# A change to a kernel

A Trainium2 kernel in raw Bass for eight cores. Each change is traced through the code before it is run; then its result is given, and at the end why.

## The inputs

From the reference program:

~~~python
D_MODEL = 1024
BATCH = 2
SEQ = 8192
DEPTH = 2
DEC_BATCH = 16
DEC_SEQ = 2048
PAST_LEN = 128
POOL_WIDTH = D_MODEL
N_POOL_GROUPS = 4
POOL_GROUP = POOL_WIDTH // N_POOL_GROUPS
POOL_WINDOWS = (2, 4, 8, 16)
CONV_WIDTH = D_MODEL
CONV_K = 3
IN_COLS = POOL_WIDTH + 3 * CONV_WIDTH + 2 * D_MODEL
FFN_HIDDEN = ((8 * D_MODEL // 3 + 255) // 256) * 256
EPS = 1e-6
kernel_name = "hybrid_pool_shortconv_encoder"
def setup_inputs(seed: int = 0) -> dict:
    key = jax.random.key(seed)
    ks = jax.random.split(key, 16)
    f32 = jnp.float32
    x_prompt = jax.random.normal(ks[0], (BATCH, SEQ, D_MODEL), f32)
    x_sample = jax.random.normal(ks[1], (DEC_BATCH, DEC_SEQ, D_MODEL), f32)
    w_in = jax.random.normal(ks[2], (DEPTH, D_MODEL, IN_COLS), f32) * D_MODEL ** -0.5
    pool_w = jax.random.normal(ks[3], (DEPTH, N_POOL_GROUPS, POOL_GROUP, POOL_GROUP), f32) * POOL_GROUP ** -0.5
    pool_scale = 1.0 + 0.1 * jax.random.normal(ks[4], (DEPTH, POOL_WIDTH), f32)
    conv_w = jax.random.normal(ks[5], (DEPTH, CONV_K, CONV_WIDTH), f32) * CONV_K ** -0.5
    w_out = jax.random.normal(ks[6], (DEPTH, D_MODEL, D_MODEL), f32) * D_MODEL ** -0.5
    w_ffn_gate = jax.random.normal(ks[7], (DEPTH, D_MODEL, FFN_HIDDEN), f32) * D_MODEL ** -0.5
    w_ffn_up = jax.random.normal(ks[8], (DEPTH, D_MODEL, FFN_HIDDEN), f32) * D_MODEL ** -0.5
    w_ffn_down = jax.random.normal(ks[9], (DEPTH, FFN_HIDDEN, D_MODEL), f32) * FFN_HIDDEN ** -0.5
    g_pre_mix = 1.0 + 0.05 * jax.random.normal(ks[10], (DEPTH, D_MODEL), f32)
    g_post_mix = 1.0 + 0.05 * jax.random.normal(ks[11], (DEPTH, D_MODEL), f32)
    g_pre_ffn = 1.0 + 0.05 * jax.random.normal(ks[12], (DEPTH, D_MODEL), f32)
    g_post_ffn = 1.0 + 0.05 * jax.random.normal(ks[13], (DEPTH, D_MODEL), f32)
    return {"x_prompt": x_prompt, "x_sample": x_sample, "w_in": w_in, "pool_w": pool_w,
            "pool_scale": pool_scale, "conv_w": conv_w, "w_out": w_out, "w_ffn_gate": w_ffn_gate,
            "w_ffn_up": w_ffn_up, "w_ffn_down": w_ffn_down, "g_pre_mix": g_pre_mix,
            "g_post_mix": g_post_mix, "g_pre_ffn": g_pre_ffn, "g_post_ffn": g_post_ffn}
~~~

## The kernel

This version passes the check below. Parts that the changes do not touch are left out, as marked.

~~~python
import collections
import contextlib
import numpy as np
import concourse.bass as bass
import concourse.mybir as mybir
from concourse.bass_utils import run_bass_kernel_spmd
F32 = mybir.dt.float32
F16 = mybir.dt.float16
BF16 = mybir.dt.bfloat16
AF = mybir.ActivationFunctionType
ALU = mybir.AluOpType
AX = mybir.AxisListType
NCORES = 8
D = 1024
KC = 8
JC = 22
DEPTH = 2
SEQ_S = 2048
HB = 26
WMAX = 768
WB = HB + WMAX + 8
NS = 8
NBMAX = 6
WIN = (2, 4, 8, 16)
EPS = 1e-6
ROWS_IN = (2 * SEQ_S + SEQ_S + 64, 2 * SEQ_S + SEQ_S + 32)
ROWS_OUT = (ROWS_IN[1], 3 * SEQ_S)
NCONST = 64 + 64 + 64 + 2
COL_SCALE, COL_TAP = 0, 8
COL_EDGE_S, COL_EDGE_P, COL_MASK = 64, 128, 192
SEC_POOL, SEC_B, SEC_C, SEC_V, SEC_GA, SEC_GB = 0, 1, 2, 3, 4, 5
IN_UNITS = ((SEC_V, SEC_C), (SEC_GB, SEC_B), (SEC_POOL, SEC_GA))
U, CV, TA, GB = 0, 1, 2, 3
# ... lines 34 to 54 left out
TILES = all_tiles()
N = len(TILES)
def blocks(width):
    return [(a, min(128, width - a)) for a in range(0, width, 128)]
FOLD_TILES = (2, 3, 4, 5)
def unit_size(kind, i):
    return 1024 if kind[0] == "d" and i == 5 else 2048
def unit_place(kind, i):
    return {"in": 0, "gu": 24, "out": 0, "d0": 4, "d1": 10}[kind] + i
def keep_tile(l, kind, i):
    return l * N // 2 + (1, 2, 2, 3, 3, 4)[(unit_place(kind, i) + (0 if kind in ("in", "gu") else 46)) % 6]
def all_units():
    out = []
    for n in range(-1, N):
        if n + 1 < N:
            out += [("in", n + 1, i) for i in range(24)]
        if n >= 0:
            out += [("gu", n, j) for j in range(JC)]
        if n + 1 < N:
            out += [("out", n + 1, i) for i in range(4)]
        if n >= 0:
            out += [("d0", n, i) for i in range(6)] + [("d1", n, i) for i in range(6)]
    return out
class Count:
    def __init__(self, seen):
        self.n = 0
        self.at_event = {}
        self.seen = seen
        self.sem = None
    def tick(self, event, by=1):
        self.n += by
        self.at_event[event] = self.n
        return by
    def also(self, event):
        self.at_event[event] = self.n
    def at(self, event):
        return self.seen.get(event, 1)
def build_once(seen):
    nc = bass.Bass("TRN2", target_bir_lowering=False)
    xin = nc.dram_tensor("xin", [ROWS_IN[0], D], F32, kind="ExternalInput").ap()
    cst = nc.dram_tensor("cst", [DEPTH, 128, NCONST], F32, kind="ExternalInput").ap()
    gains = nc.dram_tensor("gains", [DEPTH, 4, 128, D], F32, kind="ExternalInput").ap()
    w_in = nc.dram_tensor("w_in", [DEPTH, 24, 2, 128, 1024], F32, kind="ExternalInput").ap()
    w_pt = nc.dram_tensor("w_pt", [DEPTH, 4, 128, 2048], F32, kind="ExternalInput").ap()
    w_pw = nc.dram_tensor("w_pw", [DEPTH, 4, 128, 512], F32, kind="ExternalInput").ap()
    w_out = nc.dram_tensor("w_out", [DEPTH, 4, 128, 2048], F32, kind="ExternalInput").ap()
    w_gu = nc.dram_tensor("w_gu", [DEPTH, JC, 128, 2048], F32, kind="ExternalInput").ap()
    w_d = nc.dram_tensor("w_d", [DEPTH, 2, 6, 128, 2048], F32, kind="ExternalInput").ap()
    yout = nc.dram_tensor("yout", [ROWS_OUT[1], D], F32, kind="ExternalOutput").ap()
    x1 = nc.dram_tensor("x1", [ROWS_OUT[0], D], F32).ap()
    xmid = nc.dram_tensor("xmid", [DEPTH, ROWS_OUT[0], D], F32).ap()
    w_f16 = nc.dram_tensor("w_f16", [DEPTH, 46, 128, 2048], F16).ap()
    w_bf16 = nc.dram_tensor("w_bf16", [DEPTH, 16, 128, 2048], BF16).ap()
# ... lines 108 to 110 left out
    om_order, ht_order, xr_order = [], [], []
    def count(n, kind):
        return len(blocks(TILES[n].w if kind == "h" else TILES[n].fw))
    for n in (0, 1):
        ht_order += [("h", n, b) for b in range(count(n, "h"))]
    for n in range(-1, N + 1):
        if 1 <= n:
            om_order += [("d", n - 1, b) for b in range(count(n - 1, "d"))]
            xr_order += [("d", n - 1, b) for b in range(count(n - 1, "d"))]
        if 0 <= n < N - 2:
            ht_order += [("h", n + 2, b) for b in range(count(n + 2, "h"))]
        if n + 1 < N:
            om_order += [("out", n + 1, b) for b in range(count(n + 1, "out"))]
            xr_order += [("out", n + 1, b) for b in range(count(n + 1, "out"))]
            ht_order += [("f", n + 1, b) for b in range(count(n + 1, "f"))]
    om_no = {x: i for i, x in enumerate(om_order)}
    ht_no = {x: i for i, x in enumerate(ht_order)}
    xr_no = {x: i for i, x in enumerate(xr_order)}
    names = ["pe_done", "act_done", "dve_done", "pool_done", "consts"]
    names += [f"slot_loaded{i}" for i in range(NS)] + [f"{k}{i}" for k in ("fold_loaded", "fold_stored") for i in range(2)]
    names += [f"slot_stored{i}" for i in range(NS)]
    names += [f"{k}{b}" for k in ("xs_loaded", "h_turned", "f_turned") for b in range(NBMAX)]
    names += [f"gains_loaded{i}" for i in range(4)]
    names += [f"{k}{b}" for k in ("xr_loaded", "om_stored") for b in range(3)]
    sig = {n: Count(seen.get(n, {})) for n in names}
    group_order = seen.get("group_order", [])
    new_group_order = []
    pair_no = seen.get("pair_no", {})
    new_pair_no = {}
    with contextlib.ExitStack() as es:
        def sb(name, shape, dt):
            return es.enter_context(nc.sbuf_tensor(name, shape, dt))
        h_t = sb("h_t", [128, KC, WMAX], F16)
        f_t = sb("f_t", [128, KC, WMAX], F16)
        m_t = sb("m_t", [128, KC, WMAX], BF16)
        hid = sb("hid", [128, JC, WMAX], BF16)
# ... lines 147 to 161 left out
        mhalf = sb("mhalf", [128, 1], F32)
        first_sum = sb("first_sum", [128, 2], F32)
        pairs = [es.enter_context(nc.psum_tensor(f"pair{i}", [128, 1024], F32)) for i in range(4)]
        for n in names:
            sig[n].sem = es.enter_context(nc.semaphore(n))
        pe_done, act_done, dve_done, pool_done, consts = (sig[n] for n in names[:5])
        gains_loaded = [sig[f"gains_loaded{i}"] for i in range(4)]
        slot_stored = [sig[f"slot_stored{i}"] for i in range(NS)]
        slot_loaded = [sig[f"slot_loaded{i}"] for i in range(NS)]
        fold_loaded, fold_stored = ([sig[f"{k}{i}"] for i in range(2)] for k in ("fold_loaded", "fold_stored"))
        xs_loaded, h_turned, f_turned = ([sig[f"{k}{b}"] for b in range(NBMAX)]
                                         for k in ("xs_loaded", "h_turned", "f_turned"))
        xr_loaded, om_stored = ([sig[f"{k}{b}"] for b in range(3)] for k in ("xr_loaded", "om_stored"))
        def kept(l, kind, i, nel=None):
            nel = nel or unit_size(kind, i)
            return (w_f16 if kind in ("in", "gu") else w_bf16)[l, unit_place(kind, i)][:, 0:nel]
        o1 = hid[:, 0:8, :].rearrange("p a b -> p (a b)").bitcast(F32).rearrange("p (a b) -> p a b", a=NBMAX)
        def in_slot(s, kind, nel):
            return (slot16(s) if kind in ("in", "gu") else slots[s])[:, 0:nel]
        def slot16(i):
            return slots[i][:, :].bitcast(F16)
        def halves(ap, w):
            return ap[:, :].rearrange("p (a b) -> p a b", a=2)[:, :, 0:w // 2]
        def flat(ap, w):
            return ap.rearrange("p (a b) -> p a b", a=2)
        def pair_of(event):
            return pairs[pair_no.get(event, 0)]
        def col0(t):
            return HB + t.in_off
        def from16(n, kind, i):
            return n > keep_tile(TILES[n].layer, kind, i)
        def keeps(n, kind, i):
            return n == keep_tile(TILES[n].layer, kind, i)
        def x_buf(n, b):
            return xs[b % 2] if n > 0 else (xs + xr + om)[b]
        def scratch(q):
            j = 8 * (q % 2) if q < 4 else 14
            both = hid[:, j:j + 8, :].rearrange("p a b -> p (a b)").bitcast(F16)
            return both[:, 0:2048], both[:, 2048:2560], both[:, 2560:4608]
        def tensor_program(e):
            def open_pair(event):
                k = len(new_group_order)
                new_group_order.append(event)
                new_pair_no[event] = k % 4
                if k >= 4 and group_order:
                    before = group_order[k - 4]
                    if before[0] in ("V", "gb", "u", "ga", "g", "fold"):
                        e.wait_ge(act_done.sem, act_done.at(("read", before)))
                    if before[0] in ("C", "B", "out", "up", "d0", "d1"):
                        e.wait_ge(dve_done.sem, dve_done.at(("read", before)))
                return pairs[k % 4]
            def unit(kind, n, i):
                u = unit_no[(kind, n, i)]
                e.wait_ge(slot_loaded[u % NS].sem, slot_loaded[u % NS].at(u))
                return u % NS
            def used(kind, n, i):
                pe_done.also(("used", unit_no[(kind, n, i)]))
            def project(event, w, rhs, width):
                p = open_pair(event)
                hw = width // 2
                for k in range(KC):
                    for a in range(2):
                        i = e.matmul(p[:, a * 512:a * 512 + hw], lhsT=w[:, k * 128:k * 128 + 128],
                                     rhs=rhs[:, k, a * hw:a * hw + hw], start=(k == 0), stop=(k == KC - 1))
                i.then_inc(pe_done.sem, pe_done.tick(event))
            def fold(q):
                e.wait_ge(fold_loaded[q % 2].sem, fold_loaded[q % 2].at(q))
                for hf in range(2):
                    p = open_pair(("fold", q, hf))
                    for i4 in range(4):
                        for uc in range(2):
                            k = hf * 4 + i4
                            i = e.matmul(p[:, i4 * 256:i4 * 256 + 256],
                                         lhsT=scratch(q)[0][:, uc * 1024 + k * 128:uc * 1024 + k * 128 + 128],
                                         rhs=scratch(q)[1][:, uc * 256:uc * 256 + 256],
                                         start=(uc == 0), stop=(uc == 1))
                    i.then_inc(pe_done.sem, pe_done.tick(("fold", q, hf)))
            def down(kind, n):
                bl = blocks(TILES[n].fw)
                ps = []
                for us in ((0,), (1,), (2,), (3, 4, 5)):
                    for u in us:
                        unit(kind, n, u)
                    for b, (a, nr) in enumerate(bl):
# ... lines 246 to 252 left out
                        if us[-1] == 5:
                            i.then_inc(pe_done.sem, pe_done.tick((kind, n, "block", b)))
                    if us[-1] < 5:
                        i.then_inc(pe_done.sem, pe_done.tick((kind, n, "part", us[0])))
                    for u in us:
                        used(kind, n, u)
            fold(0)
            fold(1)
            def mixer(n):
                t = TILES[n]
                for b in range(len(blocks(t.w))):
                    e.wait_ge(h_turned[b].sem, h_turned[b].at(n))
                for c in range(KC):
                    for i, names2 in enumerate((("V", "C"), ("gb", "B"), ("u", "ga"))):
                        s = unit("in", n, 3 * c + i)
                        for a in range(2):
                            project((names2[a], n, c), slot16(s)[:, a * 1024:a * 1024 + 1024], h_t, t.w)
                        used("in", n, 3 * c + i)
                    if n == 0 and c < 2:
                        fold(c + 2)
                    if n in FOLD_TILES and c == 3:
                        fold(4 + n - FOLD_TILES[0])
            def gate_up(n):
                t = TILES[n]
                for b in range(len(blocks(t.fw))):
                    e.wait_ge(f_turned[b].sem, f_turned[b].at(n))
                for j in range(JC):
                    s = unit("gu", n, j)
                    project(("g", n, j), slot16(s)[:, 0:1024], f_t, t.fw)
                    project(("up", n, j), slot16(s)[:, 1024:2048], f_t, t.fw)
                    used("gu", n, j)
            def mixer_out(n):
                e.wait_ge(pool_done.sem, pool_done.at(("m", n, KC - 1)))
                for b, (a, nr) in enumerate(blocks(TILES[n].fw)):
                    p = open_pair(("out", n, b))
                    for k in range(KC):
# ... lines 289 to 291 left out
                        for hf in range(2):
                            i = e.matmul(p[0:nr, hf * 512:hf * 512 + 512], lhsT=m_t[:, k, a:a + nr],
                                         rhs=slots[s][:, (k % 2) * 1024 + hf * 512:(k % 2) * 1024 + hf * 512 + 512],
                                         start=(k == 0), stop=(k == KC - 1))
                    i.then_inc(pe_done.sem, pe_done.tick(("out", n, b)))
                for i in range(4):
                    used("out", n, i)
            for n in range(-1, N):
# ... lines 300 to 305 left out
                if n >= 0:
                    e.wait_ge(dve_done.sem, dve_done.at(("hid", n, JC - 1)))
                    down("d0", n)
                    down("d1", n)
        def scalar_program(e):
            e.preload_act_table_set("silu_and_others")
            squares = []
            def square_sum(src, nr, kind, b, event):
                k = len(squares)
                squares.append(event)
                if k >= 1:
                    e.wait_ge(act_done.sem, act_done.at(squares[k - 1]))
                e.activation(out=junk[0:nr, 0:src.shape[-1]], in_=src, func=AF.Square,
                             accum_out=ssq[0:nr, kind, b:b + 1]).then_inc(act_done.sem, act_done.tick(event))
            def norm1_squares(n, b):
                nr = blocks(TILES[n].w)[b][1]
                e.wait_ge(xs_loaded[b].sem, xs_loaded[b].at(n))
                if n > 0:
                    e.wait_ge(pool_done.sem, pool_done.at(("r", 0, n - 1, b)))
                square_sum(x_buf(n, b)[0:nr, :], nr, 0, b, ("ss", 0, n, b))
            def mid_squares(n, b):
                nr = blocks(TILES[n].fw)[b][1]
                e.wait_ge(dve_done.sem, dve_done.at(("xm", n, b)))
                square_sum(om[om_no[("out", n, b)] % 3][0:nr, :], nr, 2, b, ("ss", 2, n, b))
            for l in range(DEPTH):
                e.wait_ge(consts.sem, 32)
            def fold_copy(q):
                for hf in range(2):
                    e.wait_ge(pe_done.sem, pe_done.at(("fold", q, hf)))
                    if q >= 2:
                        e.wait_ge(fold_stored[q % 2].sem, fold_stored[q % 2].at(q - 2))
                    e.activation(out=scratch(q)[2][:, hf * 1024:hf * 1024 + 1024], in_=pair_of(("fold", q, hf))[:, :],
                                 func=AF.Copy).then_inc(act_done.sem, act_done.tick(("read", ("fold", q, hf))))
            def keep_weights(kind, n, i):
                if keeps(n, kind, i):
                    u = unit_no[(kind, n, i)]
                    s = u % NS
                    e.wait_ge(slot_loaded[s].sem, slot_loaded[s].at(u))
                    e.dma_start(out=kept(TILES[n].layer, kind, i), in_=in_slot(s, kind, unit_size(kind, i))).then_inc(
                        slot_stored[s].sem, slot_stored[s].tick(u, 16))
            for b in range(len(blocks(TILES[0].w))):
                norm1_squares(0, b)
            fold_copy(0)
            fold_copy(1)
            def mixer(n):
                t = TILES[n]
                for c in range(KC):
                    buf = mix[c % 2]
                    e.wait_ge(pool_done.sem, pool_done.at(("histin", n, c)))
                    for what, kind in (("V", CV), ("gb", GB), ("u", U), ("ga", TA)):
                        dst = flat(buf[:, kind, HB:HB + t.w], t.w)
                        src = halves(pair_of((what, n, c)), t.w)
                        e.wait_ge(pe_done.sem, pe_done.at((what, n, c)))
                        if what == "V":
                            i = e.activation(out=dst, in_=src, func=AF.Copy)
                        elif what == "u":
                            i = e.activation(out=dst, in_=src, func=AF.Copy, scale=cs[t.layer][:, COL_SCALE + c:COL_SCALE + c + 1])
                        else:
                            i = e.activation(out=dst, in_=src, func=AF.Tanh, scale=0.5)
                        i.then_inc(act_done.sem, act_done.tick(("read", (what, n, c))))
                    for i in range(3):
                        keep_weights("in", n, 3 * c + i)
                    if n == 0 and c < 2:
                        fold_copy(c + 2)
                    if n in FOLD_TILES and c == 3:
                        fold_copy(4 + n - FOLD_TILES[0])
                    if n == 0 and c >= 5:
                        norm1_squares(1, c - 5)
            def gate_up(n):
                t = TILES[n]
                for j in range(JC):
                    e.wait_ge(pe_done.sem, pe_done.at(("g", n, j)))
                    if j >= 4:
                        e.wait_ge(dve_done.sem, dve_done.at(("hid", n, j - 4)))
                    elif n + 1 < N and j % 2 == 0:
                        e.wait_ge(pool_done.sem, pool_done.at(("m", n + 1, 6 + j // 2)))
                    e.activation(out=flat(tmp[j % 4][:, 0:t.fw], t.fw), in_=halves(pair_of(("g", n, j)), t.fw),
                                 func=AF.Silu).then_inc(act_done.sem, act_done.tick(("read", ("g", n, j))))
                    keep_weights("gu", n, j)
                    if n + 2 < N and j % 3 == 1 and j // 3 < count(n + 2, "h"):
                        norm1_squares(n + 2, j // 3)
            def mixer_out(n):
                for i in range(4):
                    keep_weights("out", n, i)
                bl = blocks(TILES[n].fw)
                for b, (a, nr) in enumerate(bl):
                    e.wait_ge(pe_done.sem, pe_done.at(("out", n, b)))
                    square_sum(pair_of(("out", n, b))[0:nr, :], nr, 1, b, ("ss", 1, n, b))
                    if b >= 2:
                        mid_squares(n, b - 2)
                for b in range(len(bl) - 2, len(bl)):
                    mid_squares(n, b)
            def down(half, n):
                for i in range(6):
                    keep_weights(f"d{half}", n, i)
                for b, (a, nr) in enumerate(blocks(TILES[n].fw)):
                    e.wait_ge(dve_done.sem, dve_done.at((f"o{half}", n, b)))
                    square_sum((o0, o1)[half][0:nr, b, :], nr, 3 + half, b, ("ss", 3 + half, n, b))
# ... lines 404 to 416 left out
        def vector_program(e):
            def step(ins, event):
                ins.then_inc(dve_done.sem, dve_done.tick(event))
            def own(event):
                e.wait_ge(dve_done.sem, dve_done.at(event))
            def stt(out, in0, scalar, in1, op0, op1):
                return e.scalar_tensor_tensor(out=out, in0=in0, scalar=scalar, in1=in1, op0=op0, op1=op1)
            def tt(out, in0, in1, op):
                return e.tensor_tensor(out=out, in0=in0, in1=in1, op=op)
            def scaled_by_r(kind, src, nr, b, gain, event):
                k = ht_no[event]
                if k >= 3:
                    was = ht_order[k - 3]
                    turned = (h_turned if was[0] == "h" else f_turned)[was[2]]
                    e.wait_ge(turned.sem, turned.at(was[1]))
                e.wait_ge(pool_done.sem, pool_done.at(("r", kind, event[1], b)))
                step(stt(ht[k % 3][0:nr, :], src, rst[0:nr, kind, b:b + 1], gain[0:nr, :], ALU.mult, ALU.mult), event)
            def norm1(n, b):
                t = TILES[n]
                nr = blocks(t.w)[b][1]
                if b == 0:
                    e.wait_ge(gains_loaded[0].sem, gains_loaded[0].at(t.layer))
                e.wait_ge(xs_loaded[b].sem, xs_loaded[b].at(n))
                scaled_by_r(0, x_buf(n, b)[0:nr, :], nr, b, g_pre[0], ("h", n, b))
            def norm2(n, b):
                t = TILES[n]
                nr = blocks(t.fw)[b][1]
                if b == 0:
                    e.wait_ge(gains_loaded[2].sem, gains_loaded[2].at(t.layer))
                scaled_by_r(2, om[om_no[("out", n, b)] % 3][0:nr, :], nr, b, g_pre[1], ("f", n, b))
            def om_free(key):
                k = om_no[key]
                if k >= 3:
                    was = om_order[k - 3]
                    e.wait_ge(om_stored[(k - 3) % 3].sem, om_stored[(k - 3) % 3].at(was))
                    if was[0] == "out":
                        e.wait_ge(act_done.sem, act_done.at(("ss", 2, was[1], was[2])))
                        own(("f",) + was[1:])
                return om[k % 3]
            e.memset(mhalf[:], -0.5).then_inc(dve_done.sem, dve_done.tick("mhalf"))
            e.wait_ge(consts.sem, 32)
            for b in range(len(blocks(TILES[0].w))):
                norm1(0, b)
            def mixer(n):
# ... lines 461 to 463 left out
                for c in range(KC):
# ... lines 465 to 467 left out
                    ws, cv = tmp[2 * (c % 2)][:, 0:fw], tmp[2 * (c % 2) + 1][:, 0:fw]
                    e.wait_ge(pe_done.sem, pe_done.at(("C", n, c)))
                    e.wait_ge(act_done.sem, act_done.at(("read", ("V", n, c))))
                    dst = flat(buf[:, CV, HB:HB + t.w], t.w)
                    step(tt(dst, halves(pair_of(("C", n, c)), t.w), dst, ALU.mult), ("read", ("C", n, c)))
                    e.wait_ge(pe_done.sem, pe_done.at(("B", n, c)))
                    e.wait_ge(act_done.sem, act_done.at(("read", ("gb", n, c))))
                    dst = flat(buf[:, GB, HB:HB + t.w], t.w)
# ... lines 476 to 503 left out
                        own(("edge", n, c))
                    if t.edge_r is not None:
                        step(tt(ws[:, t.edge_r:t.edge_r + 8], ws[:, t.edge_r:t.edge_r + 8], cst_l[:, base + 8:base + 16], ALU.mult),
                             ("edge", n, c))
                        own(("edge", n, c))
                    step(stt(ws, ws, 1.0 / wdw, buf[:, U, f0:f0 + fw], ALU.mult, ALU.subtract), ("ya", n, c))
                    own(("ya", n, c))
                    e.wait_ge(act_done.sem, act_done.at(("read", ("ga", n, c))))
                    step(stt(ws, buf[:, TA, f0:f0 + fw], 1.0, ws, ALU.add, ALU.mult), ("gated", n, c))
                    if n >= 2 and c < count(n - 2, "d"):
                        down_norm(n - 2, c)
                    if n == 0 and c >= 5:
                        norm1(1, c - 5)
            def gate_up(n):
                t = TILES[n]
                if n == 0:
                    for b in range(2):
                        e.wait_ge(fold_stored[b].sem, fold_stored[b].at(2 + b))
                if n + 1 in FOLD_TILES:
                    q = 4 + n + 1 - FOLD_TILES[0]
                    e.wait_ge(fold_stored[q % 2].sem, fold_stored[q % 2].at(q))
                for j in range(JC):
                    e.wait_ge(pe_done.sem, pe_done.at(("up", n, j)))
                    e.wait_ge(act_done.sem, act_done.at(("read", ("g", n, j))))
                    step(tt(flat(hid[:, j, 0:t.fw], t.fw), halves(pair_of(("up", n, j)), t.fw), flat(tmp[j % 4][:, 0:t.fw], t.fw),
                            ALU.mult), ("read", ("up", n, j)))
                    dve_done.also(("hid", n, j))
                    if n + 2 < N and j % 3 == 2 and j // 3 < count(n + 2, "h"):
                        norm1(n + 2, j // 3)
            def mixer_out(n):
# ... lines 534 to 550 left out
            def down_copy(half, n, b):
                nr = blocks(TILES[n].fw)[b][1]
                kind = f"d{half}"
                e.wait_ge(pe_done.sem, pe_done.at((kind, n, "block", b)))
                step(e.tensor_copy(out=(o0, o1)[half][0:nr, b, :],
                                   in_=pair_of((kind, n, b // 2))[0:nr, (b % 2) * 512:(b % 2) * 512 + 512]), (f"o{half}", n, b))
                dve_done.also(("read", (kind, n, b // 2)))
            def down_norm(n, b):
                key = ("d", n, b)
                nr = blocks(TILES[n].fw)[b][1]
                o = om_free(key)
                if b == 0:
                    e.wait_ge(gains_loaded[3].sem, gains_loaded[3].at(TILES[n].layer))
                e.wait_ge(pool_done.sem, pool_done.at(("r", 3, n, b)))
                for half, src in enumerate((o0, o1)):
                    step(stt(o[0:nr, half * 512:half * 512 + 512], src[0:nr, b, :], rst[0:nr, 3, b:b + 1],
                             g_post[1][0:nr, half * 512:half * 512 + 512], ALU.mult, ALU.mult), ("od", n, b))
                own(("od", n, b))
                e.wait_ge(xr_loaded[xr_no[key] % 3].sem, xr_loaded[xr_no[key] % 3].at(key))
                step(tt(o[0:nr, :], o[0:nr, :], xr[xr_no[key] % 3][0:nr, :], ALU.add), ("xo", n, b))
            for n in range(-1, N):
                if n + 1 < N:
                    mixer(n + 1)
                if n == -1:
                    for b in range(3, count(1, "h")):
                        norm1(1, b)
                if n == N - 1:
                    for b in range(count(n - 1, "d")):
                        down_norm(n - 1, b)
                if n >= 0:
                    gate_up(n)
                if n + 1 < N:
                    mixer_out(n + 1)
                if n >= 0:
                    nb = count(n, "d")
                    for b in range(nb):
                        down_copy(0, n, b)
                    for b in range(nb):
                        down_copy(1, n, b)
                        if n == N - 1 and b >= 1:
                            down_norm(n, b - 1)
            down_norm(N - 1, count(N - 1, "d") - 1)
        def gpsimd_program(e):
            def step(ins, event):
                ins.then_inc(pool_done.sem, pool_done.tick(event))
            def own(event):
                e.wait_ge(pool_done.sem, pool_done.at(event))
            def load(u):
                if u >= len(units):
                    return
                kind, n, i = units[u]
                l = TILES[n].layer
                s = u % NS
                if u >= NS:
                    e.wait_ge(pe_done.sem, pe_done.at(("used", u - NS)))
                    if keeps(units[u - NS][1], units[u - NS][0], units[u - NS][2]):
                        e.wait_ge(slot_stored[s].sem, slot_stored[s].at(u - NS))
                nel = unit_size(kind, i)
                if from16(n, kind, i):
                    e.dma_start(out=in_slot(s, kind, nel), in_=kept(l, kind, i)).then_inc(
                        slot_loaded[s].sem, slot_loaded[s].tick(u, 16))
                elif kind == "in" and i % 3 == 2:
                    q = l * 4 + i // 6
                    if n == l * N // 2:
                        e.wait_ge(fold_stored[q % 2].sem, fold_stored[q % 2].at(q))
                    e.dma_start(out=slot16(s)[:, 0:1024], in_=kept(l, kind, i, 1024)).then_inc(
                        slot_loaded[s].sem, slot_loaded[s].tick(("first", u), 16))
                    e.dma_start(out=slot16(s)[:, 1024:2048], in_=w_in[l, i, 1]).then_inc(
                        slot_loaded[s].sem, slot_loaded[s].tick(u, 16))
                elif kind == "in":
                    e.dma_start(out=slot16(s).rearrange("p (a b) -> p a b", a=2), in_=w_in[l, i].rearrange("a p b -> p a b")).then_inc(
                        slot_loaded[s].sem, slot_loaded[s].tick(u, 16))
                elif kind == "gu":
                    e.dma_start(out=slot16(s), in_=w_gu[l, i]).then_inc(slot_loaded[s].sem, slot_loaded[s].tick(u, 16))
                elif kind == "out":
                    e.dma_start(out=slots[s][:, :], in_=w_out[l, i]).then_inc(slot_loaded[s].sem, slot_loaded[s].tick(u, 16))
                else:
                    e.dma_start(out=slots[s][:, 0:nel], in_=w_d[l, int(kind[1]), i][:, 0:nel]).then_inc(
                        slot_loaded[s].sem, slot_loaded[s].tick(u, 16))
            def after(kind, n, i):
                load(unit_no[(kind, n, i)] + NS)
            def rstd(kind, n, b, nr, eps, event=None):
                a = ssq[0:nr, kind, b:b + 1]
                if kind == 3:
                    e.wait_ge(act_done.sem, act_done.at(("ss", 4, n, b)))
                    step(e.tensor_tensor(out=a, in0=a, in1=ssq[0:nr, 4, b:b + 1], op=ALU.add), ("both", n, b))
                    own(("both", n, b))
                else:
                    e.wait_ge(act_done.sem, act_done.at(("ss", kind, n, b)))
                step(e.tensor_scalar(out=a, in0=a, scalar1=1.0 / D, scalar2=eps, op0=ALU.mult, op1=ALU.add), ("mean", kind, n, b))
                own(("mean", kind, n, b))
                step(e.tensor_tensor(out=rst[0:nr, kind, b:b + 1], in0=a, in1=mhalf[0:nr, :], op=ALU.pow), event or ("r", kind, n, b))
# ... lines 643 to 656 left out
            def hist_in(n, c):
                t = TILES[n]
                buf = mix[c % 2]
                if t.first:
                    step(e.memset(buf[:, :, 0:HB], 0.0), ("histin", n, c))
                else:
                    step(e.tensor_copy(out=buf[:, :, 0:HB], in_=hist[:, c, :, :]), ("histin", n, c))
                if t.last:
                    step(e.memset(buf[:, 0:2, HB + t.w:HB + t.w + 8], 0.0), ("histin", n, c))
            def load_gain(l, i):
                dst = (g_pre[0], g_post[0], g_pre[1], g_post[1])[i]
                e.dma_start(out=dst[:, :], in_=gains[l, i]).then_inc(gains_loaded[i].sem, gains_loaded[i].tick(l, 16))
            for l in range(DEPTH):
                e.dma_start(out=cs[l][:, :], in_=cst[l]).then_inc(consts.sem, consts.tick(l, 16))
            def load_fold(q):
                if 2 <= q < 4:
                    e.wait_ge(pe_done.sem, pe_done.at(("fold", q - 2, 1)))
                if q >= 4:
                    t = FOLD_TILES[0] + q - 4
                    e.wait_ge(pe_done.sem, pe_done.at(("d1", t - 2, "block", count(t - 2, "d") - 1)))
                e.dma_start(out=scratch(q)[0], in_=w_pt[q // 4, q % 4]).then_inc(
                    fold_loaded[q % 2].sem, fold_loaded[q % 2].tick(("first", q), 16))
                e.dma_start(out=scratch(q)[1], in_=w_pw[q // 4, q % 4]).then_inc(
                    fold_loaded[q % 2].sem, fold_loaded[q % 2].tick(q, 16))
            load_gain(0, 0)
            load(0)
            load_fold(0)
            e.wait_ge(dve_done.sem, dve_done.at("mhalf"))
            for b, (a, nr) in enumerate(blocks(TILES[0].w)):
                norm1_rstd(0, b)
                if b == 1:
                    load(1)
                if b == 3:
                    load_fold(1)
            for u in range(2, NS):
                load(u)
            load_fold(2)
            load_fold(3)
            for i in range(1, 4):
                load_gain(0, i)
            hist_in(0, 0)
            hist_in(0, 1)
            def mixer(n):
                t = TILES[n]
                for c in range(KC):
                    for i in range(3):
                        after("in", n, 3 * c + i)
                    if n in FOLD_TILES and c == 0:
                        load_fold(4 + n - FOLD_TILES[0])
                    if n > 0 and c == 0:
                        e.wait_ge(pe_done.sem, pe_done.at(("out", n - 1, count(n - 1, "out") - 1)))
                    e.wait_ge(dve_done.sem, dve_done.at(("gated", n, c)))
                    step(e.tensor_tensor(out=m_t[:, c, 0:t.fw], in0=tmp[2 * (c % 2)][:, 0:t.fw], in1=tmp[2 * (c % 2) + 1][:, 0:t.fw],
# ... lines 710 to 720 left out
            def gate_up(n):
                if n == N // 2 - 2:
                    e.wait_ge(dve_done.sem, dve_done.at(("h", n + 1, count(n + 1, "h") - 1)))
                    load_gain(1, 0)
                if n == N // 2 - 1:
                    e.wait_ge(dve_done.sem, dve_done.at(("f", n, count(n, "f") - 1)))
                    load_gain(1, 1)
                    load_gain(1, 2)
                if n == N // 2:
                    e.wait_ge(dve_done.sem, dve_done.at(("od", n - 1, count(n - 1, "d") - 1)))
                    load_gain(1, 3)
                for j in range(JC):
                    after("gu", n, j)
                    if n + 2 < N and j % 3 == 1 and j // 3 < count(n + 2, "h"):
                        norm1_rstd(n + 2, j // 3)
            def mixer_out(n):
                bl = blocks(TILES[n].fw)
                for b, (a, nr) in enumerate(bl):
                    if b == len(bl) - 1:
                        for i in range(4):
                            after("out", n, i)
                    rstd(1, n, b, nr, 4 * EPS)
                    if b >= 1:
                        rstd(2, n, b - 1, bl[b - 1][1], EPS)
                rstd(2, n, len(bl) - 1, bl[-1][1], EPS)
            def down(n):
                bl = blocks(TILES[n].fw)
                for i in range(6):
                    after("d0", n, i)
                for i in range(3):
                    after("d1", n, i)
                for b, (a, nr) in enumerate(bl):
                    if b == len(bl) - 1:
                        for i in range(3, 6):
                            after("d1", n, i)
                    rstd(3, n, b, nr, EPS)
# ... lines 757 to 768 left out
        def sync_program(e):
            def load_xs(n, b):
                t = TILES[n]
                a, nr = blocks(t.w)[b]
                if t.layer == 1:
                    for k in range(3):
                        e.wait_ge(om_stored[k].sem, om_stored[k].at(("upto", n, b, k)))
                if n > 0 and b >= 2:
                    e.wait_ge(dve_done.sem, dve_done.at(("h", n, b - 2)))
                elif n > 0:
                    pb = len(blocks(TILES[n - 1].w))
                    e.wait_ge(dve_done.sem, dve_done.at(("h", n - 1, pb - 1)))
                e.dma_start(out=x_buf(n, b)[0:nr, :], in_=layer_in[t.layer][t.in_row + a:t.in_row + a + nr, :]).then_inc(
                    xs_loaded[b].sem, xs_loaded[b].tick(n, 16))
            def turn(event, turned, dst):
                kind, n, b = event
                t = TILES[n]
                a, nr = blocks(t.w if kind == "h" else t.fw)[b]
                k = ht_no[event]
                e.wait_ge(dve_done.sem, dve_done.at(event))
                e.dma_start_transpose(out=dst[:, :, a:a + nr], in_=ht[k % 3][0:nr, :]).then_inc(
                    turned[b].sem, turned[b].tick(n, 16))
            def load_xr(key):
                kind, n, b = key
                t = TILES[n]
                a, nr = blocks(t.fw)[b]
                k = xr_no[key]
                if k < 3:
                    e.wait_ge(dve_done.sem, dve_done.at(("h", 0, 2 + k)))
                else:
                    was = xr_order[k - 3]
                    e.wait_ge(dve_done.sem, dve_done.at(("xm" if was[0] == "out" else "xo",) + was[1:]))
                if kind == "out":
                    r0 = t.in_row + t.in_off + a
                    src = layer_in[t.layer][r0:r0 + nr, :]
                else:
                    o = om_no[("out", n, b)]
                    e.wait_ge(om_stored[o % 3].sem, om_stored[o % 3].at(("out", n, b)))
                    src = xmid[t.layer, t.out_row + a:t.out_row + a + nr, :]
                e.dma_start(out=xr[k % 3][0:nr, :], in_=src).then_inc(xr_loaded[k % 3].sem, xr_loaded[k % 3].tick(key, 16))
            def store_om(key):
                kind, n, b = key
                t = TILES[n]
                a, nr = blocks(t.fw)[b]
                k = om_no[key]
                e.wait_ge(dve_done.sem, dve_done.at(("xm" if kind == "out" else "xo", n, b)))
                dst = xmid[t.layer] if kind == "out" else layer_out[t.layer]
                e.dma_start(out=dst[t.out_row + a:t.out_row + a + nr, :], in_=om[k % 3][0:nr, :]).then_inc(
                    om_stored[k % 3].sem, om_stored[k % 3].tick(key, 16))
            def store_fold(q):
                e.wait_ge(act_done.sem, act_done.at(("read", ("fold", q, 1))))
                for c2 in range(2):
                    e.dma_start(out=kept(q // 4, "in", 3 * (2 * (q % 4) + c2) + 2, 1024).rearrange("p (k h) -> p k h", k=KC),
                                in_=scratch(q)[2].rearrange("p (k h) -> p k h", k=KC)[:, :, c2 * 128:c2 * 128 + 128]).then_inc(
                        fold_stored[q % 2].sem, fold_stored[q % 2].tick(q, 16))
            nb0 = len(blocks(TILES[0].w))
            for b in range(nb0):
                load_xs(0, b)
            for b in range(nb0):
                turn(("h", 0, b), h_turned, h_t)
            store_fold(0)
            store_fold(1)
            def turn_h(n):
                nb = count(n, "h")
                e.wait_ge(pe_done.sem, pe_done.at(("ga", n - 1, KC - 1)))
                for b in range(nb):
                    turn(("h", n, b), h_turned, h_t)
                    if b + 2 < nb:
                        load_xs(n, b + 2)
            def down_io(n):
                nb = count(n, "d")
                for b in range(3):
                    load_xr(("d", n, b))
                for b in range(nb):
                    store_om(("d", n, b))
                    if b + 3 < nb:
                        load_xr(("d", n, b + 3))
            for n in range(-1, N):
                if n == -1:
                    load_xs(1, 0)
                    load_xs(1, 1)
                    for q in range(2, 4):
                        store_fold(q)
                    for b in range(3):
                        load_xr(("out", 0, b))
                    turn_h(1)
                if n + 2 < N and n >= 0:
                    load_xs(n + 2, 0)
                    load_xs(n + 2, 1)
                if n >= 1:
                    down_io(n - 1)
                if n + 1 in FOLD_TILES:
                    store_fold(4 + n + 1 - FOLD_TILES[0])
                if n >= 0 and n + 1 < N:
                    for b in range(3):
                        load_xr(("out", n + 1, b))
                if n >= 0 and n + 2 < N:
                    turn_h(n + 2)
                if n + 1 < N:
                    nb = count(n + 1, "out")
                    for b in range(nb):
                        store_om(("out", n + 1, b))
                        if b + 3 < nb:
                            load_xr(("out", n + 1, b + 3))
                        if b >= 2:
                            if b == 2 and n >= 0:
                                e.wait_ge(pe_done.sem, pe_done.at(("up", n, JC - 1)))
                            turn(("f", n + 1, b - 2), f_turned, f_t)
                    for b in range(nb - 2, nb):
                        turn(("f", n + 1, b), f_turned, f_t)
            down_io(N - 1)
            for k in range(3):
                e.wait_ge(om_stored[k].sem, om_stored[k].at("end"))
        block = es.enter_context(nc.Block())
        block.sync(sync_program)
        block.gpsimd(gpsimd_program)
        block.tensor(tensor_program)
        block.scalar(scalar_program)
        block.vector(vector_program)
    table = {n: c.at_event for n, c in sig.items()}
    for n in range(N // 2, N):
        for b in range(NBMAX):
# ... lines 891 to 901 left out
def build_nc():
    _, table = build_once({})
    return build_once(table)[0]
def _kmajor(a):
    kk = a.shape[0] // 128
    return np.ascontiguousarray(a.reshape(kk, 128, a.shape[1]).transpose(1, 0, 2)).reshape(128, kk * a.shape[1])
def _vec(v):
    return np.ascontiguousarray(v.reshape(KC, 128).T)
# ... lines 910 to 934 left out
def _edges(wdw, left, right):
    half = wdw // 2
    out = np.ones(16, np.float32)
    for i in range(8):
        if left:
            out[i] = wdw / (i + half - max(i - half, 0))
        if right:
            p = i - 8
            out[8 + i] = wdw / (min(p + half, 0) - (p - half))
    return out
# ... lines 945 to 986 left out
~~~

## The check

Each version is built for the chip and then run in the instruction-level simulator with its race detector on. The run must end, and the outputs must be finite and agree with the reference within bounds. A version can fail by a data race, a semaphore race, a deadlock, NaN or inf, wrong values, a read of memory that it has not written, or a refusal by the build. The simulator fills memory that was never written with NaN and refuses most reads of bytes that still belong to an earlier tile.

## Change 1, to the kernel above

~~~diff
--- before.py
+++ after.py
@@ -195,8 +195,9 @@
         def x_buf(n, b):
             return xs[b % 2] if n > 0 else (xs + xr + om)[b]
         def scratch(q):
-            j = 8 * (q % 2) if q < 4 else 14
-            both = hid[:, j:j + 8, :].rearrange("p a b -> p (a b)").bitcast(F16)
+            j = (0, 6, 12, 0, 14, 14, 14, 14)[q]
+            both = f_t[:, 0:6, :] if q == 3 else hid[:, j:j + 6, :].bitcast(F16)
+            both = both.rearrange("p a b -> p (a b)")
             return both[:, 0:2048], both[:, 2048:2560], both[:, 2560:4608]
         def tensor_program(e):
             def open_pair(event):
@@ -268,8 +269,8 @@
                         for a in range(2):
                             project((names2[a], n, c), slot16(s)[:, a * 1024:a * 1024 + 1024], h_t, t.w)
                         used("in", n, 3 * c + i)
-                    if n == 0 and c < 2:
-                        fold(c + 2)
+                    if n == 0 and 1 <= c < 3:
+                        fold(c + 1)
                     if n in FOLD_TILES and c == 3:
                         fold(4 + n - FOLD_TILES[0])
             def gate_up(n):
@@ -365,8 +366,8 @@
                         i.then_inc(act_done.sem, act_done.tick(("read", (what, n, c))))
                     for i in range(3):
                         keep_weights("in", n, 3 * c + i)
-                    if n == 0 and c < 2:
-                        fold_copy(c + 2)
+                    if n == 0 and 1 <= c < 3:
+                        fold_copy(c + 1)
                     if n in FOLD_TILES and c == 3:
                         fold_copy(4 + n - FOLD_TILES[0])
                     if n == 0 and c >= 5:
@@ -510,7 +511,7 @@
                     own(("ya", n, c))
                     e.wait_ge(act_done.sem, act_done.at(("read", ("ga", n, c))))
                     step(stt(ws, buf[:, TA, f0:f0 + fw], 1.0, ws, ALU.add, ALU.mult), ("gated", n, c))
-                    if n >= 2 and c < count(n - 2, "d"):
+                    if 2 <= n and c < count(n - 2, "d"):
                         down_norm(n - 2, c)
                     if n == 0 and c >= 5:
                         norm1(1, c - 5)
@@ -574,9 +575,6 @@
                 if n == -1:
                     for b in range(3, count(1, "h")):
                         norm1(1, b)
-                if n == N - 1:
-                    for b in range(count(n - 1, "d")):
-                        down_norm(n - 1, b)
                 if n >= 0:
                     gate_up(n)
                 if n + 1 < N:
@@ -587,9 +585,10 @@
                         down_copy(0, n, b)
                     for b in range(nb):
                         down_copy(1, n, b)
-                        if n == N - 1 and b >= 1:
+                        if n >= N - 2 and b >= 1:
                             down_norm(n, b - 1)
-            down_norm(N - 1, count(N - 1, "d") - 1)
+                    if n >= N - 2:
+                        down_norm(n, nb - 1)
         def gpsimd_program(e):
             def step(ins, event):
                 ins.then_inc(pool_done.sem, pool_done.tick(event))
@@ -669,8 +668,6 @@
             for l in range(DEPTH):
                 e.dma_start(out=cs[l][:, :], in_=cst[l]).then_inc(consts.sem, consts.tick(l, 16))
             def load_fold(q):
-                if 2 <= q < 4:
-                    e.wait_ge(pe_done.sem, pe_done.at(("fold", q - 2, 1)))
                 if q >= 4:
                     t = FOLD_TILES[0] + q - 4
                     e.wait_ge(pe_done.sem, pe_done.at(("d1", t - 2, "block", count(t - 2, "d") - 1)))
@@ -688,10 +685,13 @@
                     load(1)
                 if b == 3:
                     load_fold(1)
-            for u in range(2, NS):
+            load(2)
+            load_fold(2)
+            for u in range(3, 6):
                 load(u)
-            load_fold(2)
             load_fold(3)
+            for u in range(6, NS):
+                load(u)
             for i in range(1, 4):
                 load_gain(0, i)
             hist_in(0, 0)
@@ -855,7 +855,7 @@
                 if n + 2 < N and n >= 0:
                     load_xs(n + 2, 0)
                     load_xs(n + 2, 1)
-                if n >= 1:
+                if 1 <= n < N - 1:
                     down_io(n - 1)
                 if n + 1 in FOLD_TILES:
                     store_fold(4 + n + 1 - FOLD_TILES[0])
@@ -871,12 +871,15 @@
                         if b + 3 < nb:
                             load_xr(("out", n + 1, b + 3))
                         if b >= 2:
+                            if b == 2 and n == -1:
+                                e.wait_ge(fold_stored[1].sem, fold_stored[1].at(3))
                             if b == 2 and n >= 0:
                                 e.wait_ge(pe_done.sem, pe_done.at(("up", n, JC - 1)))
                             turn(("f", n + 1, b - 2), f_turned, f_t)
                     for b in range(nb - 2, nb):
                         turn(("f", n + 1, b), f_turned, f_t)
-            down_io(N - 1)
+                if n >= N - 2:
+                    down_io(n)
             for k in range(3):
                 e.wait_ge(om_stored[k].sem, om_stored[k].at("end"))
         block = es.enter_context(nc.Block())
~~~

### Trace

1. The hunks in order.
 - `scratch`: start rows become (0, 6, 12, 0, 14, …), six rows each; q = 3 moves to `f_t[:, 0:6, :]`.
 - Tensor mixer: `fold(2)`, `fold(3)` move from c = 0, 1 to c = 1, 2 of tile 0.
 - Scalar mixer: `fold_copy(2)`, `fold_copy(3)` move likewise.
 - Vector mixer: `2 <= n` replaces `n >= 2`.
 - Vector main loop: the `n == N - 1` block of `down_norm(n - 1, b)` goes; the norms of tiles N-2 and N-1 follow their own `down_copy(1, …)`.
 - `load_fold`: the `pe_done` wait for q = 2, 3 goes.
 - Pool prologue: load(2), fold 2, loads 3 to 5, fold 3, loads 6 and 7.
 - Sync: `down_io(N-2)` moves to the end of trip N-2, `down_io(N-1)` to the end of trip N-1; a wait on `fold_stored[1].at(3)` stands before the first f turn.

2. Scratch shapes. Six rows of 768 are 4608 elements, and the last slice is `both[:, 2560:4608]`, so the view is filled exactly. `hid` is BF16 and the bitcast to F16 keeps 2 bytes per element; `f_t` is F16 already. Rows 0-5, 6-11 and 12-17 of `hid` are disjoint, and q = 3 has its own tensor. For q >= 4 the start stays at row 14, with the same 4608 elements. No bytes are shared among q = 0 to 3.

3. Does anything else write those bytes too early? The first real writer of `hid` is the vector engine in `gate_up(0)`, after `fold_stored[b].at(2 + b)` for b = 0, 1. Each fold makes two stores of 16, so both waits are for 64, the total of q = 0 and 2 on one semaphore and of q = 1 and 3 on the other. For `f_t` the first writer is `turn(("f", 0, 0), …)`, reached at b = 2 on trip n = -1, where the new wait for 64 on `fold_stored[1]` stands. The store of fold 3 follows the scalar copy, which follows the matmuls, so every use of the `f_t` scratch is over by then.

4. Folds 2 and 3 one c later: can a load starve? Unit 8 (c = 2) wants q = 8 // 6 = 1, folded in the prologue. Unit 14 (c = 4) wants q = 2 and is loaded from Pool's c = 2, through `after("in", 0, 6)`; fold 2 runs on the tensor engine after c = 1, before unit 6. Unit 20 (c = 6) wants q = 3 and is loaded from Pool's c = 4; fold 3 runs after c = 2. Scalar copies them after its own c = 1 and c = 2 reads, the order in which the tensor engine opens the pairs. After `fold(2)`, V and C of c = 2 wait for u and ga of c = 1, and gb waits for the read of ("fold", 2, 0), already next in the scalar stream. No cycle.

5. Removed wait, memory side. `e.wait_ge(pe_done.sem, pe_done.at(("fold", q - 2, 1)))` kept load q from overwriting scratch q-2. Those bytes are now separate. The wait also kept the increments of fold q out of `fold_loaded[q % 2]` until the tensor engine had passed its wait for fold q-2. Counts: `("first", 0)` 16, `0` 32, `("first", 2)` 48, `2` 64 on `fold_loaded[0]`; on `fold_loaded[1]` the same for 1 and 3. The tensor engine waits for 32 for folds 0 and 1, for 64 for 2 and 3.

6. Is fold 2 still ordered after the wait of fold 0? Pool now runs `load(2)` just before `load_fold(2)`. Unit 2 is ("in", 0, 2): `keep_tile` gives 2 + 0, so `from16` is false, `i % 3 == 2`, q = 0, n = 0 = l * N // 2. So Pool waits `fold_stored[0].at(0)` = 32. The store waits for the scalar read of ("fold", 0, 1), which waits for the tensor engine's fold 0, which stood behind the 32 on `fold_loaded[0]`. `fold_stored[0]` cannot be filled by fold 2 instead, since `fold_copy(2)` waits for 32 on it first. This half is ordered.

7. Is fold 3 ordered after the wait of fold 1? Between `load_fold(2)` and `load_fold(3)` Pool runs load(3), load(4), load(5). All have u < 8, so no `used` wait. Units 3 and 4 take the `kind == "in"` branch without a wait. Unit 5 has q = 5 // 6 = 0, so it waits again for `fold_stored[0]` at 32, already met. The first load with q = 1 is unit 8, issued only from Pool's mixer, after `load_fold(3)`. `load_fold(1)` itself is issued at b = 3 and nothing on Pool waits for it.

8. Could something else carry the order? The tensor engine runs `fold(0)` then `fold(1)`; Pool's knowledge reaches only the end of `fold(0)`, through `fold_stored[0]`. Scalar's `fold_copy(1)` and `store_fold(1)` come later and Pool has not waited for either. The earlier `norm1_rstd` calls (body left out) precede `load_fold(2)`. They work on sums of tile 0, which scalar issues before `fold_copy(0)`, so a wait on those sums gives no knowledge of fold 1. So when both DMAs of fold 3 are issued, the tensor engine may still sit at `fold_loaded[1] >= 32`.

9. What does that permit? Four DMAs, each adding 16 in pieces, may be outstanding on one semaphore. The Trainium skill's DMA page says that two in-flight DMAs sharing a semaphore can meet a wait before the earlier one has landed, since engines finish independently, and asks for one semaphore per in-flight slot. Issue from one Pool queue does not order completion. Increments of ("first", 3) can therefore fill the 32 meant for fold 1, and `fold(1)` could then read part of `hid` rows 6 to 11 before `w_pt` or `w_pw` arrives. Loads 3 to 5 put transfers between them, which makes this unlikely in time but does not order it.

10. End of the kernel. `om_order` and `xr_order` list out(N-1), then d(N-2), then d(N-1). The vector engine now runs `mixer_out(N-1)`, then norms of N-2, then norms of N-1: the same order. Sync stores out(N-1), then `down_io(N-2)`, then `down_io(N-1)`: also the same. `down_norm(N-2, 0)` follows `down_copy(1, N-2, 1)` and waits for r 3 of block 0, needing the squares of o0 and o1 of block 0, both copied before. d1's matmuls need only the d0 reads, all issued earlier. `om_free` for d(N-2) wants stores of out(N-1), which sync makes before `down_io(N-2)`. Pool's and scalar's main loops are left out, but the diff does not touch them. No cycle is seen there.

11. Weighing. The memory moves, the fold delay and the tail close. What stays open is the increment of `fold_loaded[1]` by fold 3, unordered with the tensor engine's wait for fold 1, because the removed wait had a second duty and load(5) resolves to q = 0 rather than 1. The missing order holds on every schedule; early reads or wrong values would need unlucky timing. A semaphore race on `fold_loaded1` is the expected first report, unless the detector takes completions of one Pool queue as ordered.

Verdict before the run: it fails with a semaphore race (chance of passing: 17 in 100).

### Result

The version failed with a semaphore race.

~~~text
SemaphoreRace: Pool (I-1780) increments semaphore 114:fold_loaded1 from 32 to 48 and is not ordered after PE (I-6761)'s wait for it >= 32, which can be met by Pool (I-1760) (incremented it to 16), Pool (I-1761) (incremented it to 32) and also by Pool (I-1761) (incremented it to 32) and this update: on hardware the wait may pass after either.
~~~

## Trying a fix

Steps 7 to 9 found this fault: Pool's I-1780 (fold 3) raises `fold_loaded1` from 32 to 48, unordered after PE's I-6761 wait for 32, meant for I-1760 and I-1761 (fold 1). Separate semaphores for the folds in flight cure it without a Pool wait.

~~~diff
--- before.py
+++ after.py
@@ -128,5 +128,5 @@
     xr_no = {x: i for i, x in enumerate(xr_order)}
     names = ["pe_done", "act_done", "dve_done", "pool_done", "consts"]
-    names += [f"slot_loaded{i}" for i in range(NS)] + [f"{k}{i}" for k in ("fold_loaded", "fold_stored") for i in range(2)]
+    names += [f"slot_loaded{i}" for i in range(NS)] + [f"fold_loaded{i}" for i in range(4)] + [f"fold_stored{i}" for i in range(2)]
     names += [f"slot_stored{i}" for i in range(NS)]
     names += [f"{k}{b}" for k in ("xs_loaded", "h_turned", "f_turned") for b in range(NBMAX)]
@@ -169,5 +169,6 @@
         slot_stored = [sig[f"slot_stored{i}"] for i in range(NS)]
         slot_loaded = [sig[f"slot_loaded{i}"] for i in range(NS)]
-        fold_loaded, fold_stored = ([sig[f"{k}{i}"] for i in range(2)] for k in ("fold_loaded", "fold_stored"))
+        fold_loaded = [sig[f"fold_loaded{i}"] for i in range(4)]
+        fold_stored = [sig[f"fold_stored{i}"] for i in range(2)]
         xs_loaded, h_turned, f_turned = ([sig[f"{k}{b}"] for b in range(NBMAX)]
                                          for k in ("xs_loaded", "h_turned", "f_turned"))
@@ -227,5 +228,5 @@
                 i.then_inc(pe_done.sem, pe_done.tick(event))
             def fold(q):
-                e.wait_ge(fold_loaded[q % 2].sem, fold_loaded[q % 2].at(q))
+                e.wait_ge(fold_loaded[q % 4].sem, fold_loaded[q % 4].at(q))
                 for hf in range(2):
                     p = open_pair(("fold", q, hf))
@@ -673,7 +674,7 @@
                     e.wait_ge(pe_done.sem, pe_done.at(("d1", t - 2, "block", count(t - 2, "d") - 1)))
                 e.dma_start(out=scratch(q)[0], in_=w_pt[q // 4, q % 4]).then_inc(
-                    fold_loaded[q % 2].sem, fold_loaded[q % 2].tick(("first", q), 16))
+                    fold_loaded[q % 4].sem, fold_loaded[q % 4].tick(("first", q), 16))
                 e.dma_start(out=scratch(q)[1], in_=w_pw[q // 4, q % 4]).then_inc(
-                    fold_loaded[q % 2].sem, fold_loaded[q % 2].tick(q, 16))
+                    fold_loaded[q % 4].sem, fold_loaded[q % 4].tick(q, 16))
             load_gain(0, 0)
             load(0)
~~~

Folds 0 to 3 each reach 32 on a semaphore of their own, so no other fold can fill a count. Folds 4 to 7 reuse them at 64, after Pool's `d1` wait, which lies behind all folds of tile 0. `fold_stored` stays in pairs, because `fold_copy` waits before the second store. Two more semaphores are a small risk; a hidden fault in the moved tail or the `f_t` scratch is the larger one. Chance of passing: 87 in 100.

The patched version passed the check.

The run confirms that the patched version is free of reported races and gives right outputs; it was not run on a chip. The patch cures the fault: another fold's load can no longer fill fold 1's count. It gives up no early load and no part of the change, only two more semaphores. The pass covers the `f_t` scratch and the moved tail together; no run tested either alone. `fold_stored` needs no mending.

## Why change 1 failed

A DMA's increment that a wait for another DMA's count did not include must be ordered after that wait, or after the increments that it did include; separate buffers do not supply this order. The rule rests on the Trainium skill's DMA page: two DMAs in flight on one semaphore can satisfy a wait before the earlier has landed. Before the change, the `pe_done` wait for `("fold", q - 2, 1)` protected these lines. On a chip, `fold(1)` could read scratch not yet loaded.

The trace in hindsight. The verdict before the run was right. Steps 5 to 8 decided it, and their findings hold: the removed wait had a second duty, and `load(5)` resolves to q = 0. One detail of step 10 is false: d1's matmuls do not need only the d0 reads. A half likely opens one pair for two blocks (the lines are left out), so at most three, and with three the wait of the first d1 pair on `group_order[k - 4]` then falls on a group before d0: the last of `out`, or of `up` in the last trip. That read is issued earlier too, so the step's conclusion stands. Step 8's remark on `norm1_rstd` leaned on a left-out body, and step 10 on left-out main loops. The result settles that the detector does not take the increments of these DMAs of one Pool queue on `fold_loaded1` as ordered. Step 6's finding that folds 0 and 2 are ordered agrees with the message, but a first report does not prove it, and the patched version, which gives each of them its own load semaphore, no longer tests it. The tail of step 10 stands unchanged in the patched version, which passed.

To carry over. When separate buffers make a wait before a DMA look needless, check whether that wait also kept the DMA's increments away from an earlier wait on the same semaphore, and follow each remaining wait to the exact load it belongs to.
